# A change to a kernel

A Trainium2 kernel in raw Bass. Each change is traced through the code before it is run; then its result is given, and at the end why.

## The inputs

From the reference program:

~~~python
D_MODEL = 1024
BATCH = 1
SEQ = 512
DEPTH = 2
HEAD_DIM = 64
GM_GROUPS = 4
GM_CHUNK = 128
GM_WIDTH = GM_GROUPS * HEAD_DIM
DA_HEADS = 4
DA_QK_DIM = HEAD_DIM // 2
DA_V_DIM = HEAD_DIM
DA_QK_WIDTH = DA_HEADS * 2 * DA_QK_DIM
DA_WIDTH = DA_HEADS * DA_V_DIM
NSA_HEADS = 8
NSA_KV_GROUPS = 2
NSA_WIDTH = NSA_HEADS * HEAD_DIM
NSA_KV_WIDTH = NSA_KV_GROUPS * HEAD_DIM
CMP_LEN = 32
CMP_STRIDE = 16
CMP_HIDDEN = 256
SLC_LEN = 64
SLC_TOPK = 16
WIN = 512
FORCE_BONUS = 1000.0
Q_BLOCK = 128
SLC_Q_BLOCK = 64
D_FF = 2816
ROPE_THETA = 10000.0
EPS = 1e-6
N_MOD = 9
D_MIX = GM_WIDTH + DA_WIDTH + NSA_WIDTH
IN_WIDTHS = (GM_WIDTH, GM_WIDTH,
             DA_QK_WIDTH, DA_QK_WIDTH, DA_WIDTH,
             NSA_WIDTH, NSA_KV_WIDTH, NSA_KV_WIDTH, NSA_KV_WIDTH,
             NSA_KV_WIDTH, NSA_KV_WIDTH, NSA_KV_WIDTH, 3 * NSA_HEADS)
D_IN = 2 * GM_WIDTH + 2 * DA_QK_WIDTH + DA_WIDTH + NSA_WIDTH + 6 * NSA_KV_WIDTH + 3 * NSA_HEADS
DEPTH_2 = 1
D_MIX_2 = D_MODEL
def setup_inputs(seed=0):
    out = dict(first_inputs(seed))
    for name, value in second_inputs(seed + 1).items():
        if name != "x":
            out[name + "_2"] = value
    return out
def setup_inputs(seed=0):
    import zlib
    import numpy as np
    out = dict(_drawn_inputs(seed))
    spreads = {}
    factors = {'gm_ln_g': 5.217, 'da_lambda': 8.0, 'da_sub_g': 4.984, 'nsa_cmp_pe': 28.253}
    for name, (base, spread) in spreads.items():
        noise = np.random.default_rng([zlib.crc32(name.encode()), seed]).standard_normal(out[name].shape)
        drawn = base * np.exp(spread * noise) if base else spread * noise
        out[name] = __import__('jax').numpy.asarray(drawn.astype(out[name].dtype))
    for name, factor in factors.items():
        out[name] = (out[name] * factor).astype(out[name].dtype)
    return out
~~~

## The kernel

This version passes the check below. Parts that the changes do not touch are left out, as marked.

~~~python
import math
from contextlib import ExitStack
import numpy as np
import concourse.bass as bass
from concourse import mybir
F32 = mybir.dt.float32
U32 = mybir.dt.uint32
F32R = mybir.dt.float32r
BF16 = mybir.dt.bfloat16
ALU = mybir.AluOpType
ACT = mybir.ActivationFunctionType
X = mybir.AxisListType.X
P = 128
D = 1024
S = 512
L = 2
KD = D // P
TT = S // P
# ... lines 19 to 21 left out
NC = (S - 32) // 16 + 1
# ... lines 23 to 26 left out
KEYS = 128
TOP = 16
PH = 8
NSEL = PH * TOP
C_IDENT, C_ONES, C_BLK, C_MASK, C_ROTD, C_ROTN = 0, 128, 256, 384, 512, 640
C_CADD, C_CMUL, C_LAM, C_STRICT, C_BLK256, C_INVC, C_IOTA = 768, 892, 1016, 1020, 1148, 1276, 1308
# ... lines 33 to 38 left out
TG, TD, TVS, TVW, TGT, NTOK = 0, 256, 512, 640, 768, 792
class Chain:
# ... lines 41 to 45 left out
    def add(self, ins):
        ins.then_inc(self.sem, 1)
        self.n += 1
    def wait(self):
        self.eng.wait_ge(self.sem, self.base + self.n)
        if self.passed is not None:
            self.eng.sem_inc(self.passed, 1)
# ... lines 53 to 58 left out
def semaphores(nc, ctx, names, stage):
    sems = {}
# ... lines 61 to 63 left out
        sems[n] = own if many else own[0]
# ... lines 65 to 69 left out
class Handover:
    def __init__(self):
        self.before, self.now = None, None
    def take(self, nc, stage, names):
        ctx = ExitStack()
        self.now = (ctx, semaphores(nc, ctx, names, stage))
        return self.now[1]
# ... lines 77 to 82 left out
        self.before = self.now
# ... lines 84 to 99 left out
        M = T.sems.take(nc, "first", "lc_c lc_silu lc_const lc_x*2 lc_par m_row*8 m_dot m_ch m_pre n_sq n_sum n_root n_rstd "
                                "w_in*4 w_hi w_lo")
# ... lines 102 to 177 left out
S_SEMS = "w_in*2 w_hi w_lo w_mm "
Q_SEMS = "n_sq n_acc n_sum n_root n_rstd "
class Stream:
    def __init__(self, nc, T, M, first):
        self.nc, self.T, self.M, self.first = nc, T, M, first
# ... lines 183 to 191 left out
            pe.sem_inc(self.M["w_mm"], 4)
# ... lines 193 to 197 left out
    def round(self, act, i, j):
        act.wait_ge(self.M["w_in"][j % 2], i * 32 + 16 * (j // 2) + 16)
        act.wait_ge(self.M["w_mm"], i * 4 + j + 1)
        self.nc.scalar.activation(self.T.whi[:, j % 4], self.T.wraw[:, j % 2], ACT.Copy).then_inc(self.M["w_hi"], 1)
    def rest(self, pool, i, j):
        pool.wait_ge(self.M["w_hi"], i * 4 + j + 1)
        self.nc.gpsimd.tensor_tensor(self.T.wlo[:, j % 4], self.T.wraw[:, j % 2], self.T.whi[:, j % 4].bitcast(F32),
                                     ALU.subtract).then_inc(self.M["w_lo"], 1)
# ... lines 206 to 221 left out
    def pair(self, pe, out, xh, xl, x_hi, x_lo, n=0, done=0, order=range(KD)):
        pe.wait_ge(self.M["w_lo"], n + 4)
        for at, k in enumerate(order):
# ... lines 225 to 235 left out
def keep_busy(nc, T, pe, out, n, width=S):
# ... lines 237 to 239 left out
HALVES = (slice(0, S // 2), slice(S // 2, S))
class Sums:
    def __init__(self, nc, T, M, acc, sq, ps):
        self.nc, self.T, self.M, self.acc, self.sq, self.ps = nc, T, M, acc, sq, ps
# ... lines 244 to 254 left out
    def add(self, pool, o):
        pool.wait_ge(self.M["n_sq"], o + 1)
        if o >= 2:
            pool.wait_ge(self.M["n_acc"], o - 1)
        self.nc.gpsimd.tensor_tensor(self.acc, self.acc, self.sq[:, o % 2], ALU.add).then_inc(self.M["n_acc"], 1)
# ... lines 260 to 274 left out
def token_sums(nc, T, out, x, first, last, tiles=range(TT)):
    for t in tiles:
        mm = nc.tensor.matmul(out[:, t:t + 1], x[:, t * P:(t + 1) * P], T.const[:, C_ONES:C_ONES + 1],
                              start=first and t == 0, stop=last and t == TT - 1, skip_group_check=True)
# ... lines 279 to 289 left out
        mm = nc.tensor.matmul(out[:, t * P:(t + 1) * P], T.wide[:, t * P:(t + 1) * P], T.const[:, C_IDENT:C_IDENT + P],
                              start=True, stop=True, skip_group_check=True)
    return mm
N_SEMS = "n_u n_hi n_lo "
def norm_split(nc, T, M, u, hi, lo, gain, shift, act=None, dve=None):
# ... lines 295 to 313 left out
        nc.vector.tensor_tensor(lo[:, k], x[:, k], hi[:, k].bitcast(F32), ALU.subtract).then_inc(M["x_lo"], 1)
# ... lines 315 to 318 left out
def ffn(nc, T, layer, which):
# ... lines 320 to 324 left out
    EARLY = 0 if which else 7
    ahead = which and layer + 1 < L
    col0, dots = (0, 16 * ahead) if which else (16 + 4 * EARLY, 56 - 4 * EARLY)
# ... lines 328 to 330 left out
    with ExitStack() as ctx:
        M = T.sems.take(nc, f"ffn{which}", FFN_SEMS)
# ... lines 333 to 342 left out
        c3.enter_context(nc.sbuf_tensor("f_hold" + T.tag + str(which), [P, 2 * (KF - KL), S], F32R))
# ... lines 344 to 354 left out
        W = Stream(nc, T, M, layer * LAYER_T + (FFN_T + PROJ_T + OUT_T if which else 0))
# ... lines 356 to 524 left out
def proj_mix(nc, T, layer):
    with ExitStack() as ctx:
        M = T.sems.take(nc, "proj_mix", N_SEMS + S_SEMS + "p_rope p_wt p_hi p_lo p_tmm p_tout z_act z_dve "
                                "r_w r_rot r_t1 r_rope r_ch r_var r_root r_tri r_vn r_gelu r_sq r_sg r_y r_sig "
                                "c_w1 c_pe c_zero c_mm1 c_silu c_turn c_hid c_mm2 c_k c_rot")
# ... lines 530 to 549 left out
        W = Stream(nc, T, M, layer * LAYER_T + FFN_T)
# ... lines 551 to 566 left out
        with nc.Block() as block:
# ... lines 568 to 588 left out
            def _(pool):
                W.ahead(pool=pool)
                def blocks(kv):
                    made = 8 * kv
                    for g in range(2):
                        pool.wait_ge(M["z_dve"], 2 * kv + g + 1)
                        src = T.z[:, (KC, VC)[kv] + g, :].rearrange("p (c l two) -> p l c two", two=2, l=8)
                        for par in range(2):
                            rows = slice(64 * par, 64 * par + 64)
                            for lo in range(2):
# ... lines 599 to 602 left out
                                pos = T.par[rows, col:col + 8].unsqueeze(2).to_broadcast([64, 8, NC])
# ... lines 604 to 846 left out
def soft_attention(nc, T):
# ... lines 848 to 866 left out
    with ExitStack() as ctx:
        M = T.sems.take(nc, "soft_attention", "a_s a_nm a_e a_rc a_pr a_ch a_t a_te a_td a_pv a_o "
                                "a_cs a_cm a_ce a_cp a_ct a_cte a_gate b_sq b_sum b_mean b_root b_wide b_mm b_y")
# ... lines 870 to 886 left out
        psS = ctx.enter_context(nc.psum_tensor("a_psS" + T.tag, [P, 2, 2, S], F32))
# ... lines 888 to 893 left out
        with nc.Block() as block:
# ... lines 895 to 898 left out
            def _(pe):
                def scores(g):
                    da, t, i, s = place(g)
                    n = P * (i + 1)
                    for h in range(2):
                        if g >= 2:
                            pe.wait_ge(M["a_e"], 2 * (g - 2) + h + 1)
                        if da:
                            p0, d = 64 * s + 32 * h, 32
                            lhs, rhs = T.z[p0:p0 + d, DQ + t, i * P:n], T.z[p0:p0 + d, DK + t, 0:n]
                        else:
                            p0, d = 64 * h, 64
                            lhs, rhs = T.z[p0:p0 + d, NQ + t, i * P:n], T.z[p0:p0 + d, (KS, KW)[s], 0:n]
                        nc.tensor.matmul(psS[:, g % 2, h, 0:n], lhs, rhs, start=True, stop=True,
                                         tile_position=(p0, 0))
                    for h in range(2):
                        mm = nc.tensor.matmul(psS[:, g % 2, h, i * P:n], T.maskb[:, 0:P], T.maskb[:, P:2 * P],
                                              start=False, stop=True, skip_group_check=True)
                        mm.then_inc(M["a_s"], 1)
# ... lines 918 to 968 left out
                def da_sums():
                    pe.wait_ge(M["b_sq"], DA_TILES)
                    for t in range(DA_TILES):
                        for i in range(TT):
                            at = SUM0 + 8 * t + 2 * i
# ... lines 974 to 1006 left out
            def _(act):
                def exps(g):
# ... lines 1009 to 1012 left out
                    for h in range(2):
                        act.wait_ge(M["a_nm"], 2 * g + h + 1)
                        at = 8 * t + 2 * i + s
# ... lines 1016 to 1045 left out
            def _(pool):
                def weigh(g):
# ... lines 1048 to 1050 left out
                    at = TGT + 3 * t + 1 + s
# ... lines 1052 to 1059 left out
            def _(dve):
# ... lines 1061 to 1063 left out
                gates = T.tok[:, :, TGT:TGT + 24:3]
# ... lines 1065 to 1074 left out
                def weights(g):
                    da, t, i, s = place(g)
                    q = g % SLOTS
                    dve.wait_ge(M["a_e"], 2 * g + 2)
                    if da:
                        n = P * (i + 1)
                        first = 8 * t + 2 * i + s
                        link(nc.vector.reciprocal(rc[:, q, 1:2], sm[:, q, 1:2]))
                        link(nc.vector.tensor_scalar(rc[:, q, 1:2], rc[:, q, 1:2], nlam[:, 0:1],
                                                     den[:, first:first + 1], ALU.mult, ALU.mult))
                        nc.vector.scalar_tensor_tensor(pb[:, q, 0, 0:n], pb[:, q, 1, 0:n], rc[:, q, 1:2],
                                                       pb[:, q, 0, 0:n], ALU.mult, ALU.add).then_inc(M["a_pr"], 1)
                    else:
                        nc.vector.reciprocal(rc[:, q], sm[:, q]).then_inc(M["a_rc"], 1)
# ... lines 1089 to 1096 left out
                def cmp_maxima(t):
# ... lines 1098 to 1103 left out
                    sc = psC[:, 0:64 * TT].rearrange("p (i r c) -> p i r c", i=TT, r=2)[:, :, :, 0:NC]
# ... lines 1105 to 1109 left out
                def cmp_weigh(t):
# ... lines 1111 to 1113 left out
                    at = TGT + 3 * t
# ... lines 1115 to 1167 left out
        M = T.sems.take(nc, "out_proj", S_SEMS + Q_SEMS + "x_hi x_lo o_res o_pre")
# ... lines 1169 to 1173 left out
        W = Stream(nc, T, M, at)
# ... lines 1175 to 1231 left out
Z_TILES = ("G0", "G1", "A0", "A1", "Q0", "K0", "PI0", "PI1", "Q1", "K1", "CH0", "CH1", "GC0", "GC1", "GB0", "GB1")
BY_DVE = ("A0", "A1", "GC0", "GC1", "GB0", "GB1")
MIX_T = 16 + KD
def second_mix(nc, T):
# ... lines 1236 to 1253 left out
    with ExitStack() as ctx:
        M = T.sems.take(nc, "second_mix", S_SEMS + "x_f x_hi x_lo p_wt v_tmm z_act z_dve "
                                "v_w v_pad v_diag v_ch v_conv v_dmm v_dc v_win v_pool v_mu v_cen v_sq v_var v_root v_rcp "
                                "v_nrm v_sc v_y k_c k_s k_sig k_scan k_w k_t k_te k_pv k_o "
                                "o_first o_piv o_low o_res n_acc n_sqa l_part l_mu l_msb l_cen l_cp l_sq l_sum l_var l_pre l_root n_rstd")
# ... lines 1259 to 1268 left out
        take = sb("k_take", [P, 2, sum(widths)])
# ... lines 1270 to 1281 left out
        psS = ctx.enter_context(nc.psum_tensor("k_psS", [P, 2, S], F32))
# ... lines 1283 to 1290 left out
        W = Stream(nc, T, M, L * LAYER_T)
# ... lines 1292 to 1304 left out
        with nc.Block() as block:
# ... lines 1306 to 1318 left out
            def _(pe):
                W.ahead(pe=pe)
                def scores(un):
                    hd, t, r, i, _ = place(un)
                    rows = slice(64 * r, 64 * r + 64)
                    wait_taken(pe, f"K{t}")
                    if un >= 2:
                        pe.wait_ge(M["k_sig"], 2 * (un - 1))
                    nc.tensor.matmul(psS[:, un % 2, 0:widths[i]], qk[rows, 2 * t, i * P:(i + 1) * P],
                                     qk[rows, 2 * t + 1, 0:widths[i]], start=True, stop=True)
                    pe.wait_ge(M["k_c"], 2)
                    nc.tensor.matmul(psS[:, un % 2, i * P:widths[i]], maskb[:, 0:P], maskb[:, P:2 * P], start=False,
                                     stop=True, skip_group_check=True).then_inc(M["k_s"], 1)
                def turn(un):
                    hd, t, r, i, cols = place(un)
                    pe.wait_ge(M["k_w"], un + 1)
                    if un >= 2:
                        pe.wait_ge(M["k_te"], un - 1)
                    for k in range(i + 1):
                        mm = nc.tensor.transpose(psT[:, un % 2, k * P:(k + 1) * P],
                                                 take[:, hd % 2, starts[i] + k * P:starts[i] + (k + 1) * P], ident)
                    mm.then_inc(M["k_t"], 1)
# ... lines 1341 to 1371 left out
                for s in range(NZ2 + 1):
# ... lines 1373 to 1375 left out
                    if 2 <= s < NZ2:
                        at = uses.index(Z_TILES[s])
# ... lines 1378 to 1544 left out
                def add(out, src, a, by):
                    nc.gpsimd.tensor_tensor(out[:, a, PADP:], src[:, a, PADP:], src[:, a, PADP - by:PADP + S - by],
                                            ALU.add).then_inc(M["v_win"], 1)
# ... lines 1548 to 1577 left out
            def _(dve):
                link = Chain(dve, M["v_ch"])
                def low(k, n):
                    dve.wait_ge(M["x_hi"], KD + n + 1)
                    nc.vector.tensor_tensor(xl[:, k], y[:, k], xh[:, k].bitcast(F32), ALU.subtract).then_inc(M["x_lo"], 1)
                def product(name, out, other):
                    dve.wait_ge(M["w_mm"], Z_TILES.index(name) + 5)
                    nc.vector.tensor_tensor(out, bank(name), other, ALU.mult).then_inc(M["z_dve"], 1)
                def weigh(un):
                    hd, t, r, i, cols = place(un)
                    n, at = widths[i], starts[i] + 16 * i
# ... lines 1589 to 1598 left out
                for k in range(KD + 1):
# ... lines 1600 to 1602 left out
                    if k:
                        dve.wait_ge(M["x_hi"], k)
                        nc.vector.tensor_tensor(xl[:, k - 1], T.xT[:, k - 1], xh[:, k - 1].bitcast(F32),
                                                ALU.subtract).then_inc(M["x_lo"], 1)
# ... lines 1607 to 1611 left out
                for s in range(3, NZ2 + 1):
# ... lines 1613 to 1648 left out
                    if s == 11:
# ... lines 1650 to 1658 left out
                        link.wait()
                        for n, rows, a in parts:
                            nc.vector.tensor_tensor(pooled[rows, a, 0:16], first[rows, a], pin[rows, a, PADP:PADP + 16],
                                                    ALU.subtract).then_inc(M["v_pool"], 1)
# ... lines 1663 to 1676 left out
                    if s == 15:
                        dve.wait_ge(M["v_mu"], 1)
                        for a in range(2):
                            nc.vector.tensor_tensor(h[:, a], h[:, a], psD[:, :], ALU.subtract).then_inc(M["v_cen"], 1)
# ... lines 1681 to 1683 left out
                nc.vector.reciprocal(T.rstd[:, :], T.rstd[:, :]).then_inc(M["v_rcp"], 1)
# ... lines 1685 to 1692 left out
                dve.wait_ge(M["w_mm"], NZ2 + 5)
# ... lines 1694 to 1701 left out
                for o in range(1, KD):
# ... lines 1703 to 1707 left out
                    dve.wait_ge(M["w_mm"], NZ2 + o + 5)
# ... lines 1709 to 1711 left out
                def center(k):
                    nc.vector.tensor_tensor(T.xT[:, k], T.xT[:, k], psO[:, :], ALU.subtract).then_inc(M["l_cen"], 1)
                dve.wait_ge(M["l_part"], 1)
                dve.wait_ge(M["o_res"], KD)
                nc.vector.tensor_tensor(acc, acc, T.xT[:, KD - 1], ALU.add).then_inc(M["n_acc"], 1)
                dve.wait_ge(M["l_sum"], 1)
                nc.vector.tensor_copy(mu2, colmu).then_inc(M["l_var"], 1)
                dve.wait_ge(M["l_var"], 1)
                link(nc.vector.tensor_tensor(mu2, mu2, mu2, ALU.mult))
                nc.vector.tensor_tensor(T.root[:, :], colsq, mu2, ALU.subtract).then_inc(M["l_var"], 1)
                dve.wait_ge(M["l_root"], 1)
                widen(nc, T, dve, M["n_rstd"])
                dve.wait_ge(M["l_msb"], 1)
# ... lines 1725 to 1730 stand in the diff
                                     T.topv[:, 2 * n].unsqueeze(2).to_broadcast(full),
                                     T.topv[:, 2 * n + 1].unsqueeze(1).to_broadcast(full), ALU.add))
    link(nc.vector.tensor_copy(B["ti"], T.topi[:, 2 * n:2 * n + 2]))
    link(nc.vector.max(B["best"][:, 0:8], B["cand"]))
    link.add(nc.vector.max_index(B["pos"][:, 0:8], B["best"][:, 0:8], B["cand"]))
    link(nc.vector.match_replace(B["rest"], B["best"][:, 0:8], B["cand"], -3e38))
    link(nc.vector.max(B["best"][:, 8:16], B["rest"]))
    link(nc.vector.max_index(B["pos"][:, 8:16], B["best"][:, 8:16], B["rest"]))
    nc.vector.tensor_scalar(B["dif"], B["best"], B["best"][:, 0:1], None, ALU.subtract).then_inc(M["h_dif"], 1)
def choose_pick(nc, T, B, link, dve, M, n):
    full = [P, TOP, TOP]
    link.add(nc.vector.tensor_scalar(B["part"][:, 0], B["pos"], 4, None, ALU.logical_shift_right))
    link(nc.vector.tensor_scalar(B["part"][:, 1], B["pos"], 15, None, ALU.bitwise_and))
    link(nc.vector.tensor_copy(B["partf"], B["part"]))
    eq = B["eq"]
    iota = T.const[:, C_IOTA:C_IOTA + TOP].unsqueeze(1).to_broadcast(full)
    for m in range(2):
        link.add(nc.vector.tensor_tensor(eq[:, m], B["partf"][:, m].unsqueeze(2).to_broadcast(full), iota,
                                         ALU.is_equal))
    link.wait()
    for m in range(2):
        link.add(nc.vector.tensor_tensor(eq[:, m], eq[:, m], B["ti"][:, m].unsqueeze(1).to_broadcast(full),
                                         ALU.mult))
    link.wait()
    link(nc.vector.tensor_reduce(B["key"], eq, X, ALU.add))
# ... lines 1756 to 1766 stand in the diff
        return n % 4 if n < 4 else n % 2
    def load(self, sp, n):
        sp.wait_ge(self.M["w_lo"], n + 1)
        sp.dma_start(self.T.wraw[:, n % 2], self.T.d["wts"][self.first + n]).then_inc(self.M["w_in"][n % 2], 16)
    def round(self, act, n):
        act.wait_ge(self.M["w_in"][n % 2], 16 * (n // 2) + 16)
        act.wait_ge(self.M["w_mm"], n + 1 if n < 6 else n + 3)
        self.nc.scalar.activation(self.T.whi[:, self.at(n)], self.T.wraw[:, n % 2], ACT.Copy).then_inc(self.M["w_hi"], 1)
    def rest(self, pool, n):
        pool.wait_ge(self.M["w_hi"], n + 1)
        self.nc.gpsimd.tensor_tensor(self.T.wlo[:, self.at(n)], self.T.wraw[:, n % 2],
                                     self.T.whi[:, self.at(n)].bitcast(F32), ALU.subtract).then_inc(self.M["w_lo"], 1)
    def part(self, pe, n, out, xh, xl, k0, k1):
        if k0 == 0:
            pe.wait_ge(self.M["w_lo"], n + 3)
        for k in range(k0, k1):
            mm = self.products(self.at(n), k, out, xh[:, k], xl[:, k], k == 0, k == KD - 1)
        if k1 == KD:
            mm.then_inc(self.M["w_mm"], 1)
# ... lines 1786 to 1805 stand in the diff
        dot, wgt, diag, aid = T.dot, T.wgt, T.diag, T.aid
        rest, st, mv = T.rest, T.st, T.mv
        tmp = q
        lnp = keys[:, :, :].rearrange("p n k -> p (n k)").rearrange("p (a d) -> p a d", a=2)
        r = q[:, :, :].rearrange("p n t -> p (n t)")
        spare = T.xT[:, :, :].rearrange("p (s k) t -> p s (k t)", k=4)
        own0 = LOW + TOPS
        spare0 = own0 + OWN
        slots = ([T.low[:, i] for i in range(LOW)] + [T.top[:, i] for i in range(TOPS)]
                 + [T.own[:, i] for i in range(OWN)] + [spare[:, i] for i in range(SPARE)])
        early = [own0 + i for i in range(OWN)] + [2, 4] + [spare0 + i for i in range(SPARE)]
        EARLY = len(early)
        late = ([s for s in range(len(slots)) if s not in early]
# ... lines 1819 to 1822 left out
        earlier = []
# ... lines 1824 to 1827 left out
        psQ = ctx.enter_context(nc.psum_tensor("e_psQ", [P, 2, S], F32))
        psS = ctx.enter_context(nc.psum_tensor("e_psS", [P, 2, S], F32))
# ... lines 1830 to 1832 left out
        def landed(eng, j):
            eng.wait_ge(M["g_uv"][slot_of[j]], 16 * turn_of[j] + 16)
        with nc.Block() as block:
            @block.sync
            def _(sp):
                T.sems.zero_before(sp)
                W.ahead(sp=sp)
                sp.dma_start(keys[:, :, :], T.d["keys"]).then_inc(M["e_keys"], 16)
                for n in range(4, NQ2):
                    W.load(sp, n)
                sp.wait_ge(M["e_sc"], NQ2)
                sp.dma_start(lnp, T.d["ln2"]).then_inc(M["g_ln"], 16)
                for t in range(TT - 1):
                    sp.wait_ge(M["g_fin"], t + 1)
                    sp.dma_start(T.d["out"][t], r).then_inc(M["g_out"], 16)
                for c in range(2):
                    sp.wait_ge(M["g_fin"], TT + c)
                    sp.dma_start(T.d["out"][TT - 1, :, c * S:(c + 1) * S], r[:, c * S:(c + 1) * S]).then_inc(M["g_out"], 16)
                sp.wait_ge(M["g_out"], 16 * (TT + 1))
            @block.gpsimd
            def _(pool):
                W.ahead(pool=pool)
# ... lines 1855 to 1861 stand in the diff
                        pool.wait_ge(M["e_x"], 2 * TT)
                        pool.wait_ge(M["x_lo"], KD)
                    elif slot_of[j] < own0:
                        pool.wait_ge(M["w_mm"], (4 if j < FIRST else NQ2) + 4)
                    nc.gpsimd.indirect_dma_start(
# ... lines 1867 to 1880 stand in the diff
                        W.rest(pool, STEP0 + n + 1)
                    gather(j)
            @block.tensor
# ... lines 1884 to 1899 stand in the diff
                    if n >= 2:
                        pe.wait_ge(M["e_xo"], n - 1)
                    for k in range(4):
                        mm = nc.tensor.transpose(psX[:, half, k * P:(k + 1) * P],
                                                 T.xT[:, 4 * half + k, t * P:(t + 1) * P], ident)
                    mm.then_inc(M["e_x"], 1)
                def query(n, k0=0, k1=KD):
                    if k0 == 0:
                        pe.wait_ge(M["e_q"], n - 1)
                    W.part(pe, n, psQ[:, n % 2], xh, xl, k0, k1)
# ... lines 1910 to 1916 stand in the diff
                def experts(s):
                    j0, size = sets[s]
                    for k in range(size):
                        j = j0 + k
                        t = j // (PH * TOP)
                        if j % (PH * TOP) == 0:
                            own_row(t)
                        landed(pe, j)
                        pe.wait_ge(M["g_diag"], j + 1)
                        for c in range(2):
                            mm = nc.tensor.matmul(banks[t % 2][c], diag[:, s % 4, k],
                                                  slots[slot_of[j]][:, D + c * S:D + (c + 1) * S], start=False,
                                                  stop=j % (PH * TOP) == PH * TOP - 1, skip_group_check=True)
                            if j == TOTAL - 1 and c == 0:
                                mm.then_inc(M["g_end"], 1)
                        mm.then_inc(M["g_mm"], 1)
                for n in range(3):
# ... lines 1934 to 1955 stand in the diff
                    experts(s)
            @block.scalar
            def _(act):
                W.ahead(act=act)
                def query(n):
                    act.wait_ge(M["w_mm"], n + 5)
                    if n >= 2:
# ... lines 1963 to 1969 stand in the diff
                    act.wait_ge(M["e_x"], n + 1)
                    nc.scalar.activation(xtok[:, t, half * S:(half + 1) * S], psX[:, half], ACT.Copy).then_inc(M["e_xo"], 1)
                def exponents(n):
                    act.wait_ge(M["h_dif"], n + 1)
                    nc.scalar.activation(B["dif"], B["dif"], ACT.Exp).then_inc(M["h_exp"], 1)
                def weights(s):
                    j0, size = sets[s]
                    act.wait_ge(M["g_dot"], j0 + size)
                    nc.scalar.activation(dot[:, s % 4, 0:size], dot[:, s % 4, 0:size],
                                         ACT.Gelu_apprx_tanh).then_inc(M["g_gelu"], 1)
                    act.wait_ge(M["g_gelu"], s + 1)
                    act.wait_ge(M["h_pick"], j0 // TOP + 1)
                    for k in range(size):
                        at = j0 % TOP + k
                        nc.scalar.activation(wgt[:, s % 4, k:k + 1], dot[:, s % 4, k:k + 1], ACT.Copy,
                                             scale=T.gates[:, j0 // TOP, at:at + 1]).then_inc(M["g_w"], 1)
                    act.wait_ge(M["g_w"], j0 + size)
                    if s >= 4:
                        act.wait_ge(M["g_mm"], sum(sets[s - 4]))
                    for k in range(size):
                        nc.scalar.activation(diag[:, s % 4, k], ident, ACT.Copy,
                                             scale=wgt[:, s % 4, k:k + 1]).then_inc(M["g_diag"], 1)
                for k in range(KD):
                    act.wait_ge(M["x_t"], k + 1)
                    nc.scalar.activation(T.xT[:, k], tmp[:, k % 2], ACT.Identity,
                                         scale=T.q1[:, Q_L1G + k:Q_L1G + k + 1],
                                         bias=T.q1[:, Q_L1B + k:Q_L1B + k + 1]).then_inc(M["x_n"], 1)
# ... lines 1997 to 2042 stand in the diff
                    if n + 2 < GROUPS:
                        exponents(n + 2)
                    for i, s in enumerate(fours(n)):
                        weights(s)
                        if i == 1 and n % PH == 0 and n >= PH:
                            act.wait_ge(M["g_st"], n // PH)
                            nc.scalar.activation(mv[:, 2:3], mv[:, 1:2], ACT.Sqrt, bias=T.eps[:, 1:2]).then_inc(M["g_rt"], 1)
                act.wait_ge(M["g_st"], TT)
                nc.scalar.activation(mv[:, 2:3], mv[:, 1:2], ACT.Sqrt, bias=T.eps[:, 1:2]).then_inc(M["g_rt"], 1)
                act.wait_ge(M["g_row"], 1)
                nc.scalar.activation(r[:, S:2 * S], banks[(TT - 1) % 2][1], ACT.Identity, bias=mv[:, 2:3],
                                     scale=mv[:, 3:4]).then_inc(M["g_row"], 1)
# ... lines 2055 to 2062 stand in the diff
                    for i, m in enumerate(at):
                        link.add(nc.vector.match_replace(rest[:, i], T.topv[:, m, 0:8], sc[i], -3e38))
                    for i, m in enumerate(at):
                        link.add(nc.vector.max_index(T.topi[:, m, 0:8], T.topv[:, m, 0:8], sc[i]))
                    link.wait()
                    for i, m in enumerate(at):
                        link.add(nc.vector.max(T.topv[:, m, 8:16], rest[:, i]))
                    link.wait()
                    for i, m in enumerate(at):
                        link.add(nc.vector.max_index(T.topi[:, m, 8:16], T.topv[:, m, 8:16], rest[:, i]))
# ... lines 2073 to 2088 stand in the diff
                    for k in range(size):
                        j = j0 + k
                        u = slots[slot_of[j]][:, 0:D]
                        landed(dve, j)
                        nc.vector.tensor_tensor_reduce(u, u, xtok[:, j // (PH * TOP)], 1.0, 0.0, ALU.mult, ALU.add,
                                                       dot[:, s % 4, k:k + 1]).then_inc(M["g_dot"], 1)
                def final(t):
                    dve.wait_ge(M["g_mm"], PH * TOP * (t + 1))
                    if t == 0:
                        dve.wait_ge(M["g_ln"], 16)
                    else:
                        dve.wait_ge(M["g_out"], 16 * t)
                    for c in range(2):
                        link.add(nc.vector.bn_stats(st[:, c], banks[t % 2][c]))
                    link.wait()
                    nc.vector.bn_aggr(mv[:, 0:2], st[:, :, :]).then_inc(M["g_st"], 1)
                    dve.wait_ge(M["g_rt"], t + 1)
                    link(nc.vector.reciprocal(mv[:, 3:4], mv[:, 2:3]))
                    for c in range(2):
                        nc.vector.tensor_scalar(r[:, c * S:(c + 1) * S], banks[t % 2][c], mv[:, 0:1], mv[:, 3:4],
                                                ALU.subtract, ALU.mult).then_inc(M["g_ch"], 1)
                    dve.wait_ge(M["g_ch"], 2 * t + 2)
                    dve.sem_inc(M["g_cp"], 1)
                    link(nc.vector.tensor_tensor(r, r, lnp[:, 0], ALU.mult))
                    nc.vector.tensor_tensor(r, r, lnp[:, 1], ALU.add).then_inc(M["g_fin"], 1)
                def last_final():
                    t = TT - 1
                    dve.wait_ge(M["g_out"], 16 * t)
                    dve.wait_ge(M["g_end"], 1)
                    link.add(nc.vector.bn_stats(st[:, 0], banks[t % 2][0]))
                    dve.wait_ge(M["g_mm"], TOTAL)
                    link(nc.vector.bn_stats(st[:, 1], banks[t % 2][1]))
                    nc.vector.bn_aggr(mv[:, 0:2], st[:, :, :]).then_inc(M["g_st"], 1)
                    dve.wait_ge(M["g_rt"], t + 1)
                    link(nc.vector.reciprocal(mv[:, 3:4], mv[:, 2:3]))
                    nc.vector.scalar_tensor_tensor(mv[:, 2:3], mv[:, 0:1], -1.0, mv[:, 3:4], ALU.mult,
                                                   ALU.mult).then_inc(M["g_row"], 1)
                    for c in range(2):
                        half = r[:, c * S:(c + 1) * S]
# ... lines 2128 to 2130 left out
                        else:
                            dve.wait_ge(M["g_row"], 2)
                        link(nc.vector.tensor_tensor(half, half, lnp[:, 0, c * S:(c + 1) * S], ALU.mult))
                        nc.vector.tensor_tensor(half, half, lnp[:, 1, c * S:(c + 1) * S], ALU.add).then_inc(M["g_fin"], 1)
                for k in range(KD + 1):
                    if 1 <= k <= 3:
                        nc.vector.tensor_tensor(T.xT[:, k + 1], T.xT[:, k + 1], T.mean[:, :],
                                                ALU.subtract).then_inc(M["x_c"], 1)
                    if k < KD:
                        if k >= 2:
                            dve.wait_ge(M["x_n"], k - 1)
                        if 2 <= k <= 4:
                            dve.wait_ge(M["x_c"], k - 1)
                        if k in (5, 6):
                            dve.wait_ge(M["x_cp"], k - 4)
                        nc.vector.tensor_tensor(tmp[:, k % 2], T.xT[:, k], T.psN[:, :], ALU.mult).then_inc(M["x_t"], 1)
                    if k:
                        dve.wait_ge(M["x_hi"], k)
                        nc.vector.tensor_tensor(xl[:, k - 1], T.xT[:, k - 1], xh[:, k - 1].bitcast(F32),
                                                ALU.subtract).then_inc(M["x_lo"], 1)
                nc.vector.tensor_scalar(aid[:, :], ident, ALPHA, None, ALU.mult).then_inc(M["g_al"], 1)
                def half(g, which):
                    if which == "best":
# ... lines 2154 to 2180 stand in the diff
                    if n + 2 < GROUPS:
                        half(n + 2, "best")
                        half(n + 2, "pick")
                    for i, s in enumerate(fours(n)):
                        dots(s)
                        u = 2 * (n - FIRST // TOP) + i
                        if i < 2 and u < 2 * NQ2:
                            kept(u)
                        if i == 1 and n % PH == 0 and n >= PH:
                            final(n // PH - 1)
                last_final()
class Tensors:
    pass
def build(nc, d):
    T = Tensors()
    T.d = d
    T.sems = Handover()
    with ExitStack() as ctx:
        sb = lambda n, s: ctx.enter_context(nc.sbuf_tensor(n, s, F32))
        T.const = sb("const", [P, C_ALL])
        T.xT = sb("xT", [P, KD, S])
        T.q1 = sb("q1", [P, Q_ALL])
        T.eps = sb("eps", [P, 16])
        T.zero = sb("zero", [P, P])
        with ExitStack() as cw:
# ... lines 2206 to 2213 left out
            T.mean = cw.enter_context(nc.sbuf_tensor("mean", [P, S], F32))
# ... lines 2215 to 2247 left out
        T.low = sb("g_low", [P, 5, 2 * D])
        sb("g_hold", [P, 2 * S + TT * D + 4096 + SLOTS_OWN * 2 * D + 2048 + 2048 + 1024 + 3072 + 256 + 128 + small])
        T.top = sb("g_top", [P, 4, 2 * D])
# ... lines 2251 to 2254 left out
        T.crow = s1("crow", [P, D])
        T.par = s1("par", [P, P_ALL])
        T.mod = s1("mod", [P, 80])
        T.gain = s1("gain", [P, 32])
        T.raw = s1("raw", [P, 112])
        T.lam = s1("lam", [P, 16])
# ... lines 2261 to 2291 left out
    for at, cos, sin, half in ((C_ROTD, C_COSD, C_SIND, 16), (C_ROTN, C_COSN, C_SINN, 32)):
# ... lines 2293 to 2379 left out
    for at, n in ((Q_CAB, "conv_a_b_2"), (Q_NG, "norm_a_g_2"), (Q_NB, "norm_a_b_2"), (Q_PSC, "pool_scale_2"),
                  (Q_L1G, "ln1_g_2"), (Q_L1B, "ln1_b_2")):
# ... lines 2382 to 2403 left out
~~~

## The check

Each version is built for the chip and then run in the instruction-level simulator with its race detector on. The run must end, and the outputs must be finite and agree with the reference within bounds. A version can fail by a data race, a semaphore race, a deadlock, NaN or inf, wrong values, a read of memory that it has not written, or a refusal by the build. The simulator fills memory that was never written with NaN and refuses most reads of bytes that still belong to an earlier tile. The race detector takes semaphore waits and drains, with what follows from them, as order. Queue order serves between TensorE's matmuls and transposes, except in the row-tile case below; on another engine it does not order a compute instruction's write after an earlier compute instruction's read, whatever the distance. It also counts as data races, when nothing orders them, two engines on one PSUM bank and 32-partition quadrant, reads included; two matmuls from different row tiles of one tiling mode into one bank and quadrant; and two Pool instructions in which different Q7 cores both read or both write the same 16 partitions, the cores being counted from each operand's start partition. A wait on an engine's compute instruction covers its earlier compute instructions. Most reads of SBUF or PSUM bytes last written under another tensor's name are refused, padding included.

## Change 1, to the kernel above

~~~diff
--- before.py
+++ after.py
@@ -1725,6 +1725,47 @@
                 center(0)
                 center(1)
         T.sems.leave()
+def choose_some(nc, T, B, link, n, at):
+    a, full = slice(at, at + 8), [P, 8, TOP]
+    iota = T.const[:, C_IOTA:C_IOTA + TOP].unsqueeze(1).to_broadcast(full)
+    link.add(nc.vector.tensor_scalar(B["part"][:, 0, a], B["pos"][:, a], 4, None, ALU.logical_shift_right))
+    link(nc.vector.tensor_scalar(B["part"][:, 1, a], B["pos"][:, a], 15, None, ALU.bitwise_and))
+    link(nc.vector.tensor_copy(B["partf"][:, :, a], B["part"][:, :, a]))
+    eq = B["eq"][:, :, a]
+    for m in range(2):
+        link.add(nc.vector.tensor_tensor(eq[:, m], B["partf"][:, m, a].unsqueeze(2).to_broadcast(full), iota,
+                                         ALU.is_equal))
+    link.wait()
+    for m in range(2):
+        link.add(nc.vector.tensor_tensor(eq[:, m], eq[:, m], B["ti"][:, m].unsqueeze(1).to_broadcast(full), ALU.mult))
+    link.wait()
+    link(nc.vector.tensor_reduce(B["key"][:, :, a], eq, X, ALU.add))
+    link(nc.vector.scalar_tensor_tensor(B["key"][:, 0, a], B["key"][:, 0, a], float(KEYS), B["key"][:, 1, a],
+                                        ALU.mult, ALU.add))
+    link(nc.vector.tensor_copy(T.idx[:, n, a], B["key"][:, 0, a]))
+def choose_first(nc, T, B, link, dve, M):
+    full = [P, TOP, TOP]
+    link.add(nc.vector.tensor_tensor(B["cand"].rearrange("p (a b) -> p a b", b=TOP),
+                                     T.topv[:, 0].unsqueeze(2).to_broadcast(full),
+                                     T.topv[:, 1].unsqueeze(1).to_broadcast(full), ALU.add))
+    link(nc.vector.tensor_copy(B["ti"], T.topi[:, 0:2]))
+    link(nc.vector.max(B["best"][:, 0:8], B["cand"]))
+    link(nc.vector.max_index(B["pos"][:, 0:8], B["best"][:, 0:8], B["cand"]))
+    choose_some(nc, T, B, link, 0, 0)
+    dve.sem_inc(M["h_some"], 1)
+    link(nc.vector.match_replace(B["rest"], B["best"][:, 0:8], B["cand"], -3e38))
+    link(nc.vector.max(B["best"][:, 8:16], B["rest"]))
+    nc.vector.tensor_scalar(B["dif"], B["best"], B["best"][:, 0:1], None, ALU.subtract).then_inc(M["h_dif"], 1)
+    link(nc.vector.max_index(B["pos"][:, 8:16], B["best"][:, 8:16], B["rest"]))
+    choose_some(nc, T, B, link, 0, 8)
+    dve.sem_inc(M["h_some"], 1)
+    choose_gates(nc, T, B, link, dve, M, 0)
+def choose_gates(nc, T, B, link, dve, M, n):
+    dve.wait_ge(M["h_exp"], n + 1)
+    link(nc.vector.tensor_reduce(B["sum"], B["dif"], X, ALU.add))
+    link(nc.vector.reciprocal(B["sum"], B["sum"]))
+    link(nc.vector.tensor_scalar(T.gates[:, n], B["dif"], B["sum"], None, ALU.mult))
+    dve.sem_inc(M["h_pick"], 1)
 def choose_best(nc, T, B, link, M, n):
     full = [P, TOP, TOP]
     link.add(nc.vector.tensor_tensor(B["cand"].rearrange("p (a b) -> p a b", b=TOP),
@@ -1756,11 +1797,7 @@
     link(nc.vector.scalar_tensor_tensor(B["key"][:, 0], B["key"][:, 0], float(KEYS), B["key"][:, 1],
                                         ALU.mult, ALU.add))
     link.add(nc.vector.tensor_copy(T.idx[:, n], B["key"][:, 0]))
-    dve.wait_ge(M["h_exp"], n + 1)
-    link(nc.vector.tensor_reduce(B["sum"], B["dif"], X, ALU.add))
-    link(nc.vector.reciprocal(B["sum"], B["sum"]))
-    link(nc.vector.tensor_scalar(T.gates[:, n], B["dif"], B["sum"], None, ALU.mult))
-    dve.sem_inc(M["h_pick"], 1)
+    choose_gates(nc, T, B, link, dve, M, n)
 SLOTS_OWN = 5
 class Queries(Stream):
     def at(self, n):
@@ -1786,20 +1823,21 @@
 def peer(nc, T):
     NQ2 = 2 * PH
     GROUPS = TT * PH
-    FIRST, PAIR, FOUR = 88, 2, 4
+    FIRST, PAIR, FOUR = 96, 2, 4
     LOW, TOPS, SPARE, OWN = 5, 4, 2, SLOTS_OWN
     PARTS = ((0, 4), (4, 4), (4, 8), (8, 8))
-    STEP0, PER = 6, len(PARTS)
+    STEP0, PER = 5, len(PARTS)
     ROWS = PAIR * PER
     TOTAL = GROUPS * TOP
     sets = ([(j, PAIR) for j in range(0, FIRST, PAIR)] + [(j, FOUR) for j in range(FIRST, TOTAL - TOP, FOUR)]
             + [(j, 1) for j in range(TOTAL - TOP, TOTAL)])
     ASETS = FIRST // PAIR
-    HALVES = {n: (n // 2 - 1, "best") if n % 2 == 0 else (n // 2 - 1, "pick") for n in range(STEP0, 2 * (FIRST // TOP) + 6)}
+    HALVES = {n: (n // 2 - 1, "best") if n % 2 == 0 else (n // 2 - 1, "pick")
+              for n in range(STEP0 + 1, 2 * (FIRST // TOP) + 6)}
     fours = lambda n: [s for s in range(ASETS, len(sets)) if sets[s][0] // TOP == n]
     with ExitStack() as ctx:
-        M = T.sems.take(nc, "peer", S_SEMS + f"x_t x_n x_hi x_lo e_keys e_q e_sc e_sv e_top e_ch e_x e_xo x_c x_cp g_uv*{LOW + TOPS + OWN + SPARE} "
-                                "g_dot g_gelu g_w g_diag g_mm g_ln g_al g_ch g_st g_cp g_rt g_fin g_out g_end g_row h_dif h_exp h_pick")
+        M = T.sems.take(nc, "peer", S_SEMS + f"x_t x_n x_hi x_lo e_keys e_q e_q0 e_s0 e_s1 e_sc e_sv e_top e_ch e_x e_xo x_c x_cp g_uv*{LOW + TOPS + OWN + SPARE} "
+                                "g_dot g_gelu g_w g_diag g_mm g_ln g_al g_ch g_st g_cp g_rt g_fin g_out g_end g_row h_dif h_exp h_pick h_some")
         W = Queries(nc, T, M, L * LAYER_T + MIX_T)
         B, xtok = T.B, T.xtok
         xh, xl, keys, q, scores_kept = T.xh, T.xl, T.keys, T.q, T.kept
@@ -1855,7 +1893,10 @@
                 for k in (5, 6):
                     nc.gpsimd.tensor_tensor(T.xT[:, k], T.xT[:, k], T.mean[:, :], ALU.subtract).then_inc(M["x_cp"], 1)
                 def gather(j):
-                    pool.wait_ge(M["h_pick"], j // TOP + 1)
+                    if j < TOP:
+                        pool.wait_ge(M["h_some"], j // 8 + 1)
+                    else:
+                        pool.wait_ge(M["h_pick"], j // TOP + 1)
                     if earlier[j] is not None:
                         pool.wait_ge(M["g_mm"], earlier[j] + 1)
                     elif slot_of[j] >= spare0:
@@ -1867,14 +1908,14 @@
                         slots[slot_of[j]], None, T.d["uv"],
                         bass.IndirectOffsetOnAxis(ap=T.idx[:, j // TOP, j % TOP:j % TOP + 1], axis=0)
                     ).then_inc(M["g_uv"][slot_of[j]], 16)
-                for n in (3, 4, 5):
-                    W.rest(pool, n)
+                W.rest(pool, 3)
+                W.rest(pool, 4)
                 for j in range(OWN):
                     gather(j)
-                W.rest(pool, 6)
+                W.rest(pool, 5)
                 for j in range(OWN, EARLY):
                     gather(j)
-                W.rest(pool, 7)
+                W.rest(pool, 6)
                 for j in range(EARLY, TOTAL):
                     n, at = divmod(j - EARLY + PAIR, ROWS)
                     if at == 0 and STEP0 + n + 1 < NQ2 and n > 0:
@@ -1884,16 +1925,20 @@
             def _(pe):
                 W.ahead(pe=pe)
                 def scores(n):
-                    if n == 0:
-                        pe.wait_ge(M["e_keys"], 16)
                     pe.wait_ge(M["e_q"], n + 1)
                     if n >= 2:
                         pe.wait_ge(M["e_top"], n - 1)
                         pe.wait_ge(M["e_sv"], n - 1)
-                    for t in range(TT):
+                    for t in range(0 if n >= 2 else 1, TT):
                         mm = nc.tensor.matmul(psS[:, n % 2, t * P:(t + 1) * P], q[:, n % 2, t * P:(t + 1) * P],
                                               keys[:, n], start=True, stop=True)
                     mm.then_inc(M["e_sc"], 1)
+                def first_scores():
+                    pe.wait_ge(M["e_keys"], 16)
+                    pe.wait_ge(M["e_q0"], 2)
+                    for n in range(2):
+                        mm = nc.tensor.matmul(psS[:, n, 0:P], q[:, n, 0:P], keys[:, n], start=True, stop=True)
+                    mm.then_inc(M["e_s0"], 1)
                 def turn(n):
                     t, half = divmod(n, 2)
                     pe.wait_ge(M["x_n"], 4 * half + 4)
@@ -1910,7 +1955,7 @@
                 def own_row(t):
                     if t >= 2:
                         pe.wait_ge(M["g_cp"], t - 1)
-                    pe.wait_ge(M["e_xo"], 2 * TT)
+                    pe.wait_ge(M["e_xo"], 2 * t + 2)
                     for c in range(2):
                         nc.tensor.matmul(banks[t % 2][c], aid[:, :], xtok[:, t, c * S:(c + 1) * S], start=True,
                                          stop=False, skip_group_check=True)
@@ -1934,22 +1979,24 @@
                     nc.tensor.matmul(psS[:, 1], ident, T.const[:, 0:S], start=True, stop=True)
                 W.pair(pe, psQ, xh, xl, M["x_hi"], M["x_lo"])
                 pe.wait_ge(M["g_al"], 1)
+                first_scores()
                 turn(0)
                 turn(1)
-                scores(0)
-                scores(1)
                 for n in range(2, STEP0):
                     query(n)
-                    if n >= 3:
+                    if n == 2:
+                        scores(0)
+                        scores(1)
+                    else:
                         scores(n - 1)
-                    if n < 5:
-                        turn(2 * n - 2)
-                        turn(2 * n - 1)
+                    turn(2 * n - 2)
+                    turn(2 * n - 1)
                 for n in range(STEP0, NQ2):
-                    scores(n - 1)
                     for i, (k0, k1) in enumerate(PARTS):
                         if k0 < k1:
                             query(n, k0, k1)
+                        if i == 0:
+                            scores(n - 1)
                         experts(PER * (n - STEP0) + i)
                 scores(NQ2 - 1)
                 for s in range(PER * (NQ2 - STEP0), len(sets)):
@@ -1963,7 +2010,10 @@
                         act.wait_ge(M["e_sc"], n - 1)
                     nc.scalar.activation(q[:, n % 2], psQ[:, n % 2], ACT.Copy).then_inc(M["e_q"], 1)
                 def keep(n):
-                    act.wait_ge(M["e_top"], n + 1)
+                    act.wait_ge(M["e_sc"], n + 1)
+                    if n < 2:
+                        nc.scalar.activation(T.mean[:, n * P:(n + 1) * P], psS[:, n, P:2 * P], ACT.Copy).then_inc(M["e_s1"], 1)
+                        act.wait_ge(M["e_s1"], n + 1)
                     nc.scalar.activation(scores_kept[:, n], psS[:, n % 2, 2 * P:4 * P], ACT.Copy).then_inc(M["e_sv"], 1)
                 def turned(n):
                     t, half = divmod(n, 2)
@@ -1997,46 +2047,49 @@
                     act.wait_ge(M["x_n"], k + 1)
                     nc.scalar.activation(xh[:, k], T.xT[:, k], ACT.Copy).then_inc(M["x_hi"], 1)
                 W.round(act, 3)
-                query(0)
-                query(1)
+                for n in range(2):
+                    act.wait_ge(M["w_mm"], n + 5)
+                    nc.scalar.activation(q[:, n, 0:P], psQ[:, n, 0:P], ACT.Copy).then_inc(M["e_q0"], 1)
                 W.round(act, 4)
-                W.round(act, 5)
+                for n in range(2):
+                    nc.scalar.activation(q[:, n, P:S], psQ[:, n, P:S], ACT.Copy).then_inc(M["e_q"], 1)
                 turned(0)
                 turned(1)
+                W.round(act, 5)
                 query(2)
+                keep(0)
+                keep(1)
                 turned(2)
                 turned(3)
-                keep(0)
-                keep(1)
                 exponents(0)
                 query(3)
                 turned(4)
                 turned(5)
                 keep(2)
                 query(4)
+                keep(3)
                 turned(6)
                 turned(7)
                 W.round(act, 6)
-                keep(3)
                 weights(0)
-                query(5)
+                keep(4)
+                weights(1)
+                weights(2)
                 exponents(1)
-                W.round(act, 7)
-                weights(1)
-                keep(4)
-                for n in range(STEP0, NQ2 + 1):
+                weights(3)
+                for n in range(STEP0 + 1, NQ2 + 1):
                     s = PER * (n - STEP0)
-                    if n > STEP0:
-                        query(n - 1)
-                        if n + 1 < NQ2:
-                            W.round(act, n + 1)
-                        weights(s)
-                        weights(s + 1)
+                    query(n - 1)
+                    if n + 1 < NQ2:
+                        W.round(act, n + 1)
+                    weights(s)
                     keep(n - 1)
-                    for i in range(2, PER):
+                    weights(s + 1)
+                    weights(s + 2)
+                    if n in HALVES and HALVES[n][1] == "best":
+                        exponents(HALVES[n][0])
+                    for i in range(3, PER):
                         weights(s + i)
-                        if i == 2 and n in HALVES and HALVES[n][1] == "best":
-                            exponents(HALVES[n][0])
                 for s in range(PER * (NQ2 - STEP0 + 1), ASETS):
                     weights(s)
                 for n in range(FIRST // TOP, GROUPS):
@@ -2055,8 +2108,7 @@
             @block.vector
             def _(dve):
                 link = Chain(dve, M["e_ch"])
-                def best(n, ts, sc):
-                    at = [t * NQ2 + n for t in ts]
+                def best(at, sc):
                     for i, m in enumerate(at):
                         link.add(nc.vector.max(T.topv[:, m, 0:8], sc[i]))
                     link.wait()
@@ -2073,16 +2125,18 @@
                     link.wait()
                 def fresh(n):
                     dve.wait_ge(M["e_sc"], n + 1)
-                    best(n, (0, 1), [psS[:, n % 2, t * P:(t + 1) * P] for t in range(2)])
+                    best((n, NQ2 + n), [psS[:, n % 2, t * P:(t + 1) * P] for t in range(2)])
                     dve.sem_inc(M["e_top"], 1)
                 def kept(u):
                     t, n = divmod(u, NQ2)
                     if u == 0:
                         dve.wait_ge(M["e_sv"], NQ2)
-                    best(n, (2 + t,), [scores_kept[:, n, t * P:(t + 1) * P]])
+                    best(((2 + t) * NQ2 + n,), [scores_kept[:, n, t * P:(t + 1) * P]])
                 def dots(s):
                     j0, size = sets[s]
                     if j0 == 0:
+                        dve.wait_ge(M["e_xo"], 2)
+                    if j0 == PH * TOP:
                         dve.wait_ge(M["e_xo"], 2 * TT)
                     if s >= 4:
                         dve.wait_ge(M["g_w"], sum(sets[s - 4]))
@@ -2154,27 +2208,39 @@
                         choose_best(nc, T, B, link, M, g)
                     else:
                         choose_pick(nc, T, B, link, dve, M, g)
-                fresh(0)
-                fresh(1)
-                half(0, "best")
-                half(0, "pick")
+                dve.wait_ge(M["e_s0"], 1)
+                best((0, 1), [psS[:, n, 0:P] for n in range(2)])
+                dve.sem_inc(M["e_top"], 2)
+                choose_first(nc, T, B, link, dve, M)
+                dve.wait_ge(M["e_s1"], 2)
+                best((NQ2, NQ2 + 1), [T.mean[:, n * P:(n + 1) * P] for n in range(2)])
                 fresh(2)
+                dots(0)
                 fresh(3)
-                dots(0)
+                dots(1)
+                dots(2)
                 half(1, "best")
-                dots(1)
+                dots(3)
+                half(1, "pick")
                 fresh(4)
-                half(1, "pick")
-                for n in range(STEP0, NQ2 + 1):
+                dots(4)
+                for n in range(STEP0 + 1, NQ2 + 1):
                     s = PER * (n - STEP0)
-                    if n > STEP0:
-                        dots(s + 1)
-                    fresh(n - 1)
-                    dots(s + 2)
-                    if n in HALVES:
-                        half(*HALVES[n])
+                    dots(s + 1)
+                    if n % 2 == 0:
+                        fresh(n - 1)
+                        dots(s + 2)
+                        if n in HALVES:
+                            half(*HALVES[n])
+                    else:
+                        if n in HALVES:
+                            half(*HALVES[n])
+                        dots(s + 2)
+                        fresh(n - 1)
                     for i in range(3, PER + 1 if n < NQ2 else PER):
                         dots(s + i)
+                if NQ2 + 1 in HALVES:
+                    half(*HALVES[NQ2 + 1])
                 for s in range(PER * (NQ2 - STEP0 + 1), ASETS):
                     dots(s)
                 for n in range(FIRST // TOP, GROUPS):
~~~

### Trace

1. The diff, hunk by hunk.
 - New `choose_some`, `choose_first`, `choose_gates`: Vector work for group 0 in two halves of 8 columns; new semaphore `h_some`.
 - `choose_pick` calls `choose_gates`.
 - Constants: `FIRST` 88 to 96, `STEP0` 6 to 5, `HALVES` from `STEP0 + 1`; new semaphores `e_q0 e_s0 e_s1 h_some`.
 - Pool: `gather` waits `h_some` for j<16; `W.rest` calls shifted.
 - Tensor: `first_scores`; `scores(0)`, `scores(1)` on t=1..3; `own_row` waits `2 * t + 2`; new order.
 - Scalar: `keep` waits `e_sc`, copies psS t=1 to `T.mean` for n<2; q copied in two parts; new order.
 - Vector: `best(at, sc)`, t=1 of n<2 from `T.mean`, new order, split `e_xo` wait.

2. Weights. NQ2=16, streams 0..15. Pool rests: 3, 4, 5, 6, then in the loop `STEP0+n+1` = 6+n for n>0, so 7 up to 15. Is every n covered once? n is (j-EARLY+2)//8. EARLY = 5+2+2 = 9; at==0 at j=15 gives n=1, rest(7); j=23 gives rest(8); n=9 gives rest(15) at j=79. Scalar rounds: 3, 4, 5, 6, then in the loop n=6..16 does `round(n+1)` while n+1<16: 7..15. Complete. rest(3) needs `w_hi` 4, given by round 3.

3. Ring of weights slots: `at(n)` = n for n<4, else n%2. Round 4 waits `w_mm` 5, query 0 done; round 5 waits 6, query 1. Round 6 (slot 0) waits n+3=9, which is query 4 done under w_mm base 4 (query n gives n+5). Slot 0 was used by 0, 4, 6, so 9 is right. Scalar places round 6 after query(4), which waits `w_mm` 9: satisfied. Round 7 at n=6 follows query(5), `w_mm` 10: right.

4. PE order: pair (queries 0, 1), first_scores, turn 0, 1, query 2, scores 0, 1, turn 2, 3, query 3, scores 2, turn 4, 5, query 4, scores 3, turn 6, 7; then n=5: query(5, 0..4), scores(4), experts(0), part (4,4) plus experts(1), part (4,8) plus experts(2), experts(3).
 Query 2 waits `e_q` 1. `psQ[:,0]` was read by both Scalar copies of q, and `e_q` follows `e_q0` on the same engine, so both reads are covered. The second copy reads `psQ[:, n, P:S]` after `w_mm` was already awaited.
 Query 2 also waits `w_lo` 5, fed by rest(4): round 4 precedes. Query 3 waits `w_lo` 6, fed by rest(5), which Pool issues after gather 0..4, after `h_some` 1. That comes from Vector after `e_s0`: it does not depend on query 3. Query 4 waits `w_lo` 7, from rest(6), after gathers 5..8.

5. Can those gathers block? gather(8) needs `h_some` 2, given by choose_first before `choose_gates`. Slots 7 and 8 in early order: own (0..4), 2, 4 (indices 5, 6, low slots, `w_mm` (j<FIRST) 4+4=8), spare (7, 8). `w_mm` 8 is query 3 done (3+5). Query 3 waits `w_lo` 6 from rest(5), issued before gather 5. No cycle. Spare gathers wait `e_x` 8: all eight turns. turn 6, 7 now follow query 4 on PE, and query 4 waits `w_lo` 7.
 Is rest(6) issued after the spare gathers? Pool: gather(5..8), then rest(6). query(n) → `W.part` waits `w_lo` n+3. Correct step 4: query 2 needs 5, and `w_lo` 5 means five rests or base offset.

6. What is the count base of `w_lo`? `load(n)` waits `w_lo` n+1 with n from 4, reloading `wraw[n%2]`; rest(n-2) must be done, so after rest(m) the count is m+3 when n=m+2. `rest(n)` waits `w_hi` n+1 and round increments once, so `w_hi` after round(m) is m+1. Then `w_lo` n+3 for query(n) is either rest(n) with base 2 or rest(n+2) with base 0. `load(4)` reloads slot 0, last used by weights 2; rest(2) gives n+1=5 for n=4 under base 2, as needed. So base 2 fits: rest(n) yields `w_lo` n+3, and query(n) requires just rest(n). (With base 0, load(4) would need rest(4), which needs the load: impossible.) So query 4 needs `w_lo` 7 = rest(4), issued before any gather. Query 3 needs rest(3). Query 5 needs rest(5), before gather 5. Query 6 needs rest(6), after all turns are done. No cycle here.

7. Low gathers 5, 6 wait `w_mm` 8: query 3, needing `e_q` 2. Fine. Spare wait `e_x` 8: turn 6, 7 need `e_xo` 5, 6, given by turned(4), turned(5). Scalar before them: query(2), keep(0), keep(1), turned 2, 3, exponents(0), query(3), turned 4, 5. exponents(0) needs `h_dif` 1, from choose_first, after `e_s0` only and before any later wait. `choose_gates` waits `h_exp` 1, from exponents(0), which needs keep(0): `e_sc` 1, 2. scores(0) waits `e_q` 1. Scalar gives these. No loop.

8. PE `scores(2)`: waits `e_q` 3, `e_top` 1, `e_sv` 1. `e_top` gets 2 from Vector after `best((0,1))`. `psS[:,0]` t=0 is read by that best; t=1 and t=2,3 by Scalar keep, covered by `e_sv`. `e_s1` precedes `e_sv` on Scalar. Good. fresh(2) then waits `e_sc` 3 and gives `e_top` 3; scores(4) needs `e_top` 3, `e_sv` 3: right.

9. PSUM banks: `scores(0)` writes psS bank 0 columns P..S on all partitions while Vector's best for t=0 reads psS bank 0 columns 0..P. psS `[P, 2, S]` fp32: 2048 bytes per n, one bank each. Vector waits only `e_s0` 1 and then reads `psS[:, 0, 0:P]` (max, match_replace, max_index). PE `scores(0)` waits only `e_q` 1, with no `e_top` because n<2. Does anything else order PE's scores(0) after Vector's best? Between them PE runs turn(0), turn(1), waiting `x_n` 4 and 8 (earlier) and no `e_xo` until n>=2; then query(2), waiting `e_q` 1 and `w_lo` 5 (rest(2), in `W.ahead`). Lines 1884-1916 are printed in large part; turn's n>=2 wait does not apply. `e_q` comes from Scalar: `w_mm` 5, 6, round(4) (`w_in`, `w_mm` 5), the `q` copies. None follows Vector's best. So PE's write and Vector's read of one bank and all quadrants are unordered.

10. Same for keep on the Scalar side: it waits `e_sc` only, and fresh(n) waits the same `e_sc` n+1. For n=2, Scalar reads `psS[:, 0, 2P:4P]` while Vector reads `psS[:, 0, 0:2P]`, one bank. The old line was `act.wait_ge(M["e_top"], n + 1)`; the new one is `e_sc`. Does another wait order them? Scalar before keep(2): exponents(0), query(3), turned 4, 5; none waits on fresh(2). Vector's fresh(2) has no wait on `e_sv`. The two engines read one bank × quadrant together. The Trainium skill's PSUM page says that raises PSUM_COLLISION, reads against reads included. Certain by missing order.

11. Remaining places briefly. `T.mean` was read by Vector and Pool subtracts of x_c, x_cp; Scalar's write follows `x_n`, `x_t` and hence those. `own_row(0)` waits `e_xo` 2, covering turned 0, 1; dots match. Group 0 gates follow `h_pick` 1. `q[:, n, 0:P]` writer precedes first_scores by `e_q0` 2. dots(0..) waits for landings only.

12. Weighing: no cycle was found, and values look right. Steps 9 and 10 are unordered PSUM accesses by two engines on one bank and quadrant, present on every run since no semaphore joins them: PE scores(0) against Vector's best, and Vector's fresh against Scalar's keep. The expected first failure is the race report for a PSUM bank.

Verdict before the run: it fails with a data race (chance of passing: 4 in 100).

### Result

The version failed with a data race.

~~~text
PsumBankConflict: PSUM bank conflict (core 0): PE WRITE(e_psS) and the earlier DVE READ(e_psS) both use PSUM bank 6, partitions 0-31, and nothing orders them: the earlier instruction is DVE instruction #1700 and engine PE is only synchronized with DVE instructions through #1695.
Prior Instruction I-23584 : DVE MaxIndex out=[dt.uint32@topi_set:[[1024, 128], [1, 8]]] in=[dt.float32@topv_set:[[1024, 128], [1, 8]], dt.float32@e_psS_set:[[1024, 128], [1, 128]]]  update:S[peer_e_ch]++1
Current Instruction I-18744 :  PE Matmult wait:S[peer_e_q]>=1 out=[dt.float32@e_psS_set+128:[[1024, 128], [1, 128]]] in=[dt.float32@e_keysb_set:[[2048, 128], [1, 128]], dt.float32@e_qb_set+128:[[1024, 128], [1, 128]]] start_tensor_calc=True stop_tensor_calc=True tile_size=(128, 128) tile_position=(0, 0) 
~~~

## Trying a fix

Step 9 found this; step 10 found a second fault, `keep(2)` beside `fresh(2)`. DVE #1700, a `MaxIndex` on `psS` bank 6, is in the first `best`; the matmult at `e_psS`+128 is `scores(0)`, which waits only `e_q` 1. It needs `e_top` 2. `keep(n)` for n >= 2 needs `e_top` n+1, and then `keep(4)` must follow `exponents(1)`, because `fresh(4)` follows `half(1, "pick")`.

~~~diff
--- before.py
+++ after.py
@@ -1927,6 +1927,6 @@
                 def scores(n):
                     pe.wait_ge(M["e_q"], n + 1)
+                    pe.wait_ge(M["e_top"], max(2, n - 1))
                     if n >= 2:
-                        pe.wait_ge(M["e_top"], n - 1)
                         pe.wait_ge(M["e_sv"], n - 1)
                     for t in range(0 if n >= 2 else 1, TT):
@@ -2015,4 +2015,6 @@
                         nc.scalar.activation(T.mean[:, n * P:(n + 1) * P], psS[:, n, P:2 * P], ACT.Copy).then_inc(M["e_s1"], 1)
                         act.wait_ge(M["e_s1"], n + 1)
+                    else:
+                        act.wait_ge(M["e_top"], n + 1)
                     nc.scalar.activation(scores_kept[:, n], psS[:, n % 2, 2 * P:4 * P], ACT.Copy).then_inc(M["e_sv"], 1)
                 def turned(n):
@@ -2073,8 +2075,8 @@
                 W.round(act, 6)
                 weights(0)
-                keep(4)
                 weights(1)
                 weights(2)
                 exponents(1)
+                keep(4)
                 weights(3)
                 for n in range(STEP0 + 1, NQ2 + 1):
~~~

`scores(0)` and `scores(1)` now follow both first searches, and each later `keep` follows its `fresh`, so no two engines share a `psS` bank unordered. The new waits could close a loop: in the main loop every `dots` and `half` ahead of a `fresh` needs only Scalar work placed before the matching `keep`. What remains is hidden behind the first report: the layout of `banks`, `T.mean` and the slots rests on left-out lines. Chance of passing: 77 in 100.

The patched version passed the check.

The pass confirms the `e_top` waits and the new place of `keep(4)` together; no run tested one of these hunks alone, and the patched version was not run on a chip. The patch cures the fault. It gives up two overlaps: `scores(0)` and `scores(1)` beside Vector's first search, and each `keep` from `keep(2)` on beside its `fresh`. The early first group, which the change set out to add, stays.

## Why change 1 failed

The rule counts bank and 32-partition quadrant, not columns; the check's statement and the Trainium skill's PSUM page both give it. Before the change, one `scores` call wrote all four tiles and `fresh` waited on `e_sc`, while `keep` waited on `e_top`.

A run on a chip could go wrong too: the PSUM page reports `PSUM_COLLISION` and wrong data in colliding reads if the two overlap in time.

The trace in hindsight. The forecast was right, and step 9 decided it. Step 10's second fault, `keep(2)` beside `fresh(2)`, was never reported by a run; the patched version has `e_top` back for n >= 2, so it lacks it.

Step 4 is false where it says "Query 3 waits `w_lo` 6, fed by rest(5)"; it is rest(3). Likewise query 2 is fed by rest(2), not rest(4), and query 4 by rest(4), not rest(6). Step 5 repeats "Query 3 waits `w_lo` 6 from rest(5)". Step 6 corrects these by inferring the base of 2 from `load`, since the deciding `W.ahead` lines are left out. Step 11's "dots(0..) waits for landings only" is false: `dots` also waits `e_xo` 2 at `j0 == 0`, and `g_w` from the fifth set on.

To carry over. When a producer is split so that one engine consumes part of a PSUM bank early, check that every access by another engine to that bank in the same 32-partition quadrants, read or write, is ordered against the early read, directly or through other waits; disjoint columns do not separate them.
